# A change to a kernel

A Trainium2 kernel in raw Bass. Each change is traced through the code before it is run; then its result is given, and at the end why.

## The inputs

From the reference program:

~~~python
D_MODEL = 1024
BATCH = 1
SEQ = 256
DEPTH = 1
A_HEADS = 4
A_HEAD_DIM = 128
A_WIDTH = A_HEADS * A_HEAD_DIM
A_CHUNK = 128
B_WIDTH = 512
B_KERNEL = 31
C_HEADS = 8
C_NOPE = 64
C_ROPE = 32
C_QK_DIM = C_NOPE + C_ROPE
C_VDIM = 64
C_Q_RANK = 384
C_KV_RANK = 256
Q_BLOCK = 128
ROPE_THETA = 10000.0
N_BRANCHES = 3
N_EXPERTS = 16
EXPERT_FF = 1536
CAPACITY_FACTOR = 2
EPS = 1e-6
IN_SIZES = (
    A_WIDTH,
    A_WIDTH,
    A_WIDTH,
    A_WIDTH,
    4 * A_HEADS,
    2 * B_WIDTH,
    C_Q_RANK,
    C_KV_RANK,
    C_ROPE,
    N_BRANCHES * D_MODEL,
)
IN_WIDTH = int(sum(IN_SIZES))
IN_OFFSETS = tuple(int(o) for o in np.cumsum(IN_SIZES)[:-1])
DEPTH_2 = 2
N_A = DEPTH_2 // 2
N_B = DEPTH_2 - N_A
CHUNK = 128
D_GATE = D_MODEL
N_GROUPS = 8
GROUP_DIM = D_GATE // N_GROUPS
N_HEADS = 8
HEAD_DIM = 64
V_DIM = 2 * HEAD_DIM
QK_WIDTH = N_HEADS * 2 * HEAD_DIM
V_WIDTH = N_HEADS * V_DIM
D_FF = int(math.ceil(8 * D_MODEL / 3 / 256) * 256)
_drawn_inputs = setup_inputs
def setup_inputs(seed=0):
    out = dict(first_inputs(seed))
    for name, value in second_inputs(seed + 1).items():
        if name != "x":
            out[name + "_2"] = value
    return out
def setup_inputs(seed=0):
    import zlib
    import numpy as np
    out = dict(_drawn_inputs(seed))
    spreads = {}
    factors = {'a_norm_g': 25.452,
     'conv_ln_g': 19.686,
     'conv_ln_b': 19.896,
     'cq_norm_g': 8.0,
     'ckv_norm_g': 8.0,
     'q_norm_g': 8.0,
     'k_norm_g': 5.775,
     'a_v_norm_2': 66.96,
     'b_norm_2': 11.618,
     'b_lambda_2': 6.084,
     'b_subln_2': 95.764,
     'conv_b': 3.9,
     'ffn_norm_g': 8.0,
     'a_b_sp_2': 23.208,
     'ffn_norm_2': 3.753,
     'a_norm_2': 6.074,
     'kv_norm_2': 2.894}
    for name, (base, spread) in spreads.items():
        noise = np.random.default_rng([zlib.crc32(name.encode()), seed]).standard_normal(out[name].shape)
        drawn = base * np.exp(spread * noise) if base else spread * noise
        out[name] = __import__('jax').numpy.asarray(drawn.astype(out[name].dtype))
    for name, factor in factors.items():
        out[name] = (out[name] * factor).astype(out[name].dtype)
    return out
~~~

## The kernel

This version passes the check below. Parts that the changes do not touch are left out, as marked.

~~~python
import math
from contextlib import ExitStack
import concourse.bass as bass
from concourse import mybir
F32 = mybir.dt.float32
F32R = mybir.dt.float32r
ALU = mybir.AluOpType
ACT = mybir.ActivationFunctionType
AX = mybir.AxisListType
P = 128
SEQ = 256
T = SEQ // P
D = 1024
DC = D // P
# ... lines 15 to 24 left out
N_EXP, E_FF = 16, 1536
CAP = 2 * SEQ // N_EXP
# ... lines 27 to 63 left out
class Stream:
    def __init__(self, ctx, nc, name, ring, hi_bufs, lo_bufs, width=2048):
        self.width = width
        self.ring, self.slots, self.hi_bufs, self.lo_bufs = ring, ring.shape[1], hi_bufs, lo_bufs
# ... lines 68 to 72 left out
        self.used = ctx.enter_context(nc.semaphore(f"{name}_used"))
# ... lines 74 to 130 left out
def dense_granule(pe, st, g, outs, hi, lo, k0, n, first, last, turned=None, part=None):
# ... lines 132 to 168 left out
def norm_hi_act(act, m, n, banks, hi, gain, ready, base, some=range(DC)):
# ... lines 170 to 172 left out
def norm_lo_dve(dve, m, n, banks, hi, lo, gain, hi_ready, lo_ready, base, some=range(DC)):
# ... lines 174 to 188 left out
def mixer(nc, m, I):
    with ExitStack() as ctx:
        def sb(name, shape, dt=F32):
            return ctx.enter_context(nc.sbuf_tensor("sb_" + name, shape, dt))
        def sem(name):
            return ctx.enter_context(nc.semaphore(name))
        ring = m.mid[:, :].rearrange("p (s n) -> p s n", s=6)
        st = Stream(ctx, nc, "mix", ring[:, :, :], 5, 5, GRAN)
        st.place_halves(ctx, nc, "mix")
        ps = m.ps
# ... lines 199 to 284 left out
        turns = sb("turns", [P, 2, 4, T, 16])
# ... lines 286 to 310 left out
        gates_ready, fabs_ready, fexp_ready, logl_ready = (sem(s) for s in ("gates_ready", "fabs_ready", "fexp_ready", "logl_ready"))
        logf_ready, fcum_ps, ir_ready, irow_ps, irow_ready = (
            sem(s) for s in ("logf_ready", "fcum_ps", "ir_ready", "irow_ps", "irow_ready"))
        csum_ready, crstd_ready, cnorm_ready, cturn_ps, chi_ready, clo_ready = (
            sem(s) for s in ("csum_ready", "crstd_ready", "cnorm_ready", "cturn_ps", "chi_ready", "clo_ready"))
        pad_ready, sig_ready, u_ready, uturn_ps, upad_ready, conv_step = (
            sem(s) for s in ("pad_ready", "sig_ready", "u_ready", "uturn_ps", "upad_ready", "conv_step"))
        ctok_ps, bvar_ready, brstd_ready, bn_ready, bturn_ps, silu_ready, ybhi, yblo = (
            sem(s) for s in ("ctok_ps", "bvar_ready", "brstd_ready", "bn_ready", "bturn_ps", "silu_ready", "ybhi", "yblo"))
        qsq_ready, ksq_ready, hss_ready, hrs_ready, qrope_ready, krope_ready, kh_ready = (
            sem(s) for s in ("qsq_ready", "ksq_ready", "hss_ready", "hrs_ready", "qrope_ready", "krope_ready", "kh_ready"))
        qk_ps, qkT_ready, ib_ps, mneg_ready, decay_ready, emt_ready, score_ps, amat_ready, amT_ps, amT_ready, h_ps, hsum_ready, hrstd_ready, hn_ready, hturn_ps, yahi, yalo = (
            sem(s) for s in ("qk_ps", "qkT_ready", "ib_ps", "mneg_ready", "decay_ready", "emt_ready", "score_ps",
                             "amat_ready", "amT_ps", "amT_ready", "h_ps", "hsum_ready", "hrstd_ready", "hn_ready",
                             "hturn_ps", "yahi", "yalo"))
        cqk_ps, cT_ready, cs_ps, cmx_ready, cexp_ready, prT_ps, prT_ready, co_ps, otok_ready, cturned_ps, ychi, yclo = (
            sem(s) for s in ("cqk_ps", "cT_ready", "cs_ps", "cmx_ready", "cexp_ready", "prT_ps",
                             "prT_ready", "co_ps", "otok_ready", "cturned_ps", "ychi", "yclo"))
        merged_ready, mturn_ps, xnT_act, xnT_dve, x0_squared, x1_ready = (
            sem(s) for s in ("merged_ready", "mturn_ps", "xnT_act", "xnT_dve", "x0_squared", "x1_ready"))
# ... lines 331 to 430 left out
        def _(sp):
            sp.dma_start(m.x[:, :, :], I["x"][0].rearrange("(t p) d -> p t d", p=P)).then_inc(x_in, 16)
            for g in range(n_gran):
                st.load(sp, g)
                if g == LOOK - 1:
                    first = P + 8
                    sp.dma_start(m.consts[:, first:], I["c_consts"][:, first:]).then_inc(rows_in, 16)
                    sp.dma_start(m.rows[:, :], I["v_rows"]).then_inc(rows_in, 16)
# ... lines 439 to 456 left out
        def _(act):
            first = P + 8
            act.dma_start(m.consts[:, 0:first], I["c_consts"][:, 0:first]).then_inc(const_in, 16)
# ... lines 460 to 473 left out
            for what, v in steps:
                if what == "split":
                    st.split_hi(act, v)
                elif what == "evac" and v not in by_dve:
                    b = zbanks(v)
                    n = blocks[v][0][3]
                    act.wait_ge(st.used, last_gran(v) + 1)
                    if v in ("u0", "u1"):
                        c0 = int(v[1]) * half_w
                        for t in range(T):
                            act.activation(u[:, t, c0:c0 + half_w], ps[:, b[t], half_w:], ACT.Sigmoid,
                                           scale=m.rstd[:, t:t + 1]).then_inc(sig_ready, 1)
                    elif v in ("cq", "ckvg"):
# ... lines 487 to 492 left out
                        for t in range(T):
                            if v == "ckvg":
                                act.activation(amatT[:, t, 0:C_ROPE], ps[:, b[t], C_KVR:N_CKV], ACT.Square,
                                               scale=m.rstd[:, t:t + 1], accum_out=krss[:, t:t + 1])
# ... lines 497 to 538 left out
                elif what == "gate1":
                    act.wait_ge(fabs_ready, 1)
                    act.activation(fexp[:, :], fabs[:, :], ACT.Exp, scale=-1.0).then_inc(fexp_ready, 1)
                    act.wait_ge(fexp_ready, 1)
                    act.activation(fabs[:, :], fexp[:, :], ACT.Ln, bias=1.0).then_inc(logl_ready, 1)
                elif what == "cturn":
                    for c in range(5):
                        act.wait_ge(cturn_ps, 1)
                        gain = (col(m, "cq")[:, c:c + 1] if c < 3 else col(m, "ckv")[:, c - 3:c - 2])
                        act.activation(chi[:, c, :], cslot(c), ACT.Copy, scale=gain).then_inc(chi_ready, 1)
                elif what == "uturn":
                    act.wait_ge(pad_ready, 1)
                    act.wait_ge(uturn_ps, v + 1)
                    for c in (2 * v, 2 * v + 1):
                        act.activation(upad[:, c, B_PAD:B_PAD + SEQ],
                                       ps[:, (SC, SD)[v], (c % 2) * SEQ:(c % 2 + 1) * SEQ],
                                       ACT.Copy).then_inc(upad_ready, 1)
                elif what == "m1":
                    act.wait_ge(qk_ps, v + 1)
                    act.activation(qkT[:, :, :].rearrange("p a s -> p (a s)"), ps[:, SA, :], ACT.Copy).then_inc(qkT_ready, 1)
                elif what == "m1b":
# ... lines 560 to 563 left out
                    act.activation(mstat[:, 2, :], mstat[:, 1, :], ACT.Exp, scale=-1.0).then_inc(emt_ready, 1)
                elif what == "m3":
                    act.wait_ge(amT_ps, v + 1)
                    act.activation(amatT[:, :, :].rearrange("p a s -> p (a s)"), ps[:, SB, :], ACT.Copy).then_inc(amT_ready, 1)
# ... lines 568 to 572 left out
                elif what == "m5":
                    act.wait_ge(hturn_ps, v + 1)
                    act.activation(yhi["a"][:, v, :], ps[:, SA, SEQ:2 * SEQ], ACT.Copy,
                                   scale=col(m, "a_norm")[:, v:v + 1]).then_inc(yahi, 1)
                elif what == "c1":
# ... lines 578 to 580 left out
                    act.activation(cT[:, 1], two(SC)[0:C_QK, :, SEQ:], ACT.Copy, scale=qk_gain[0:C_QK, :]).then_inc(cT_ready, 1)
# ... lines 582 to 589 left out
                elif what == "c3":
                    act.wait_ge(prT_ps, v + 1)
                    act.activation(prT[:, :, :, :].rearrange("p j s q -> p j (s q)"), two(SC), ACT.Copy).then_inc(prT_ready, 1)
                elif what == "c5":
                    act.wait_ge(cturned_ps, v + 1)
                    act.activation(yhi["c"][:, v, :], ps[:, SD, 0:SEQ], ACT.Copy).then_inc(ychi, 1)
                elif what == "b4":
                    act.wait_ge(bturn_ps, 1)
                    act.wait_ge(ctok_ps, 1)
                    for c in range(4):
                        act.activation(silu[:, c, :], ps[:, (SA, SB)[c // 2], (c % 2) * SEQ:(c % 2 + 1) * SEQ], ACT.Silu,
                                       bias=col(m, "ln_b")[:, c:c + 1],
                                       scale=col(m, "ln_g")[:, c:c + 1]).then_inc(silu_ready, 1)
                elif what == "b5":
                    act.wait_ge(st.used, last_gran("gt5") + 1)
                    for c in range(4):
                        act.wait_ge(silu_ready, c + 1)
                        act.activation(yhi["b"][:, c, :], silu[:, c, :], ACT.Copy).then_inc(ybhi, 1)
                elif what == "mturn":
                    for c in range(4 * v, 4 * v + 4):
                        act.wait_ge(mturn_ps, c // 2 + 1)
                        act.activation(xhi[:, c, :], turned_ps(m, [SA, SB, SC, SD], c), ACT.Copy,
                                       scale=0.5).then_inc(xhi_ready, 1)
                elif what == "xturn":
# ... lines 614 to 620 left out
                    for c in (4 * v, 4 * v + 1):
                        act.wait_ge(m.xturn_ps, 4 + c // 2 + 1)
                        act.activation(xnT[:, c, :], turned_ps(m, [SA, SB, SC, SD], c), ACT.Copy,
                                       scale=col(m, "ffn")[:, c:c + 1]).then_inc(xnT_act, 1)
# ... lines 625 to 829 left out
        def _(dve):
# ... lines 831 to 863 left out
            for what, v in steps:
                if what == "split":
                    st.split_lo(dve, v)
                elif what == "evac" and v in ("u0", "u1"):
                    b, j = zbanks(v), int(v[1])
                    dve.wait_ge(st.used, last_gran(v) + 1)
# ... lines 870 to 880 left out
                elif what == "evac" and v in by_dve:
                    b = zbanks(v)
                    dve.wait_ge(st.used, last_gran(v) + 1)
# ... lines 884 to 942 left out
                elif what == "cturn":
                    for c in range(5):
                        dve.wait_ge(chi_ready, min(5, 2 * (c // 2) + 2))
                        gain = (col(m, "cq")[:, c:c + 1] if c < 3 else col(m, "ckv")[:, c - 3:c - 2])
# ... lines 947 to 982 left out
                elif what == "kmul":
# ... lines 984 to 986 left out
                    rs = hrs[:, 1, :, :].unsqueeze(3)
                    nope = kvh[:, :, :, C_ROPE:C_QK]
                    dve.tensor_tensor(nope, nope, rs.to_broadcast([P, T, C_HEADS, C_NOPE]), ALU.mult)
                    dve.tensor_tensor(kvh[:, :, :, 0:C_ROPE], krr[:, :, :].unsqueeze(2).to_broadcast([P, T, C_HEADS, C_ROPE]),
                                      rs.to_broadcast([P, T, C_HEADS, C_ROPE]), ALU.mult).then_inc(kh_ready, 1)
                elif what == "m1":
# ... lines 993 to 995 left out
                    for j, (a, n) in enumerate(parts):
# ... lines 997 to 1005 left out
                elif what == "m2":
                    dve.wait_ge(score_ps, v + 1)
                    dve.wait_ge(emt_ready, v + 1)
                    for j, (a, n) in enumerate(parts):
# ... lines 1010 to 1044 left out
                elif what == "c4":
# ... lines 1046 to 1048 left out
                    dve.tensor_tensor(otok[:, :, :, :], ps[:, SC, 0:SEQ].rearrange("p (t j d) -> p t j d", t=T, j=2),
                                      csm[:, 1, :, :].unsqueeze(3).to_broadcast([P, T, 2, C_V]), ALU.mult).then_inc(otok_ready, 1)
# ... lines 1051 to 1084 left out
        def _(pool):
# ... lines 1086 to 1095 left out
            for what, v in steps:
# ... lines 1097 to 1101 left out
                elif what in ("qss", "kss") and (what, v) != ("qss", 0):
# ... lines 1103 to 1105 left out
                    ins = pool.tensor_tensor(hrs[:, a, :, :].rearrange("p t h -> p (t h)"), hms[:, a, :, :].rearrange("p t h -> p (t h)"),
                                             m.half[:, 0:1].to_broadcast([P, T * C_HEADS]), ALU.pow)
# ... lines 1108 to 1119 left out
            pool.wait_ge(m.sumsq_ready, 2 * T)
            link(pool.tensor_tensor(m.sumsq[:, :], m.sumsq2[:, 0, :], m.sumsq2[:, 1, :], ALU.add))
            norm_pool(pool, m, 1)
FJ = E_FF // (P // CAP)
FB = FJ // P
GK = 2
SLOT = GK * E_FF
RING, RING2, MID = 4, 3, 2
NGU = 8
EARLY = NGU
# ... lines 1130 to 1141 stand in the diff
        room, u = m.ring2, u - RING
    elif u < RING + RING2 + MID:
        room, u = m.mid, u - RING - RING2
    else:
        room, u = m.e_ring, u - RING - RING2 - MID
    return room[:, u * SLOT:(u + 1) * SLOT]
def load_expert(sp, m, I, e, i, unit=None):
    w = I["w_e_gate"] if i < 4 else I["w_e_up"]
# ... lines 1150 to 1160 stand in the diff
    src = I["w_e_down"][0, e, :, :].rearrange("(j p b) n -> p j (b n)", b=FB, p=P)[:, :, b0 * D:(b0 + nb) * D]
    sp.dma_start(expert_unit(m, NGU)[:, b0 * D:(b0 + nb) * D], src[:, 0, :]).then_inc(m.e_landed[NGU + i], 16)
    dst = m.e_ring[:, 0:3 * SLOT].rearrange("p (j n) -> p j n", j=3)[:, :, b0 * D:(b0 + nb) * D]
    sp.dma_start(dst, src[:, 1:, :]).then_inc(m.e_landed[NGU + i], 16)
def load_group(sp, m, I, e, j):
    src = I["w_e_down"][0, e, :, :].rearrange("(j p b) n -> p j (b n)", b=FB, p=P)[:, j, :]
    sp.dma_start(expert_unit(m, NGU + j), src).then_inc(m.e_landed[NGU + j // JP], 16)
def experts(nc, m, I, st):
    with ExitStack() as ctx:
        def sb(name, shape, dt=F32):
            return ctx.enter_context(nc.sbuf_tensor("sb_" + name, shape, dt))
        def sem(name):
            return ctx.enter_context(nc.semaphore(name))
        ps = m.ps
        J = P // CAP
# ... lines 1176 to 1182 stand in the diff
        work, sel, rank = (m.xs[0:N_EXP, 1, i * SEQ:(i + 1) * SEQ] for i in range(3))
        one = const(m, "ones")[0:N_EXP, 0:1].to_broadcast([N_EXP, SEQ])
# ... lines 1185 to 1203 stand in the diff
        gain = col(m, "ffn_pk")
        def by_rows(x):
            return x.rearrange("p (q k) -> p k q", k=DC)
        block = ctx.enter_context(nc.Block())
        @block.sync
        def _(sp):
            def load(e, i):
                sp.wait_ge(used, e * NS + (i + 1 - NS))
                if i < NGU:
                    load_expert(sp, m, I, e, i)
                else:
                    for j in range((i - NGU) * JP, (i - NGU + 1) * JP):
                        load_group(sp, m, I, e, j)
            def load_gate_up(e):
                for i in PAIRS:
                    sp.wait_ge(used, e * NS + (i + 2 - NS))
                    load_pair(sp, m, I, e, i)
                for i in range(len(PAIRS) * 2, NGU):
                    load(e, i)
            load_group(sp, m, I, 0, 1)
# ... lines 1224 to 1232 stand in the diff
                for i in range(NGU, NS):
                    load(e, i)
            load_gate_up(LAST)
            sp.wait_ge(used, LAST * NS)
            for i in range(2):
                load_last_rows(sp, m, I, LAST, i)
        @block.scalar
        def _(act):
            act.wait_ge(smx_ready, 1)
            for t in range(T):
                ins = act.activation(aff[:, t, :], ps[:, LOGIT, t * N_EXP:(t + 1) * N_EXP], ACT.Exp,
                                     bias=smx[:, 1, t:t + 1], scale=m.rstd[:, t:t + 1], accum_out=ssum[:, 0, t:t + 1])
            ins.then_inc(exp_ready, 1)
            for t in range(T):
                act.activation(xn[:, :, t, :], by_rows(m.x[:, t, :]), ACT.Copy, scale=m.rstd[:, t:t + 1]).then_inc(xn_ready, 1)
            def hidden(e):
                act.wait_ge(used, e * NS + 4)
                act.activation(sg[:, :], ps[:, GATE, 0:FJ], ACT.Silu).then_inc(sg_ready, 1)
            def out(e):
                act.wait_ge(g_ps, e + 1)
                act.activation(gs, ps[:, UP, 0:SEQ], ACT.Copy).then_inc(gs_ready, 1)
                act.wait_ge(y0_ps, e + 1)
# ... lines 1255 to 1264 stand in the diff
            hidden(LAST)
        @block.tensor
        def _(pe):
            def start_sum(t, h):
                pe.matmul(ps[:, ACC[2 * t + h], :], m.ident, m.x[:, t, h * BANK:(h + 1) * BANK], start=True, stop=True)
            start_sum(1, 0)
            pe.wait_ge(aff_ready, T)
            for t in range(T):
                mm = pe.transpose(ps[0:N_EXP, AFF, t * P:(t + 1) * P], aff[:, t, :], m.ident)
            mm.then_inc(affT_ps, 1)
            for t, h in ((1, 1), (0, 0), (0, 1)):
                start_sum(t, h)
            for h in range(WARM):
                pe.matmul(ps[:, GATE, :], m.ident, m.x[:, 0, 0:BANK], start=True, stop=True)
            pe.wait_ge(rank_ready, 1)
# ... lines 1280 to 1301 stand in the diff
                        k = (i % 4) * GK + q
                        for j in range(J):
                            mm = pe.matmul(ps[j * CAP:(j + 1) * CAP, GATE if i < 4 else UP, 0:FJ], xgs[:, k, :],
                                           rows[:, q * E_FF + j * FJ:q * E_FF + (j + 1) * FJ],
                                           start=k == 0, stop=k == DC - 1)
                    mm.then_inc(used, 1)
            def out(e):
                pe.wait_ge(h_ready, e + 1)
# ... lines 1310 to 1315 stand in the diff
                mm.then_inc(g_ps, 1)
                pe.wait_ge(hT_ready, e + 1)
                for i in range(NGU, NS):
                    pe.wait_ge(landed[i], e * (16 * JP) + 16 * JP)
                    for h in range(2):
                        for b in range(FB):
                            for q in range(JP):
                                j = (i - NGU) * JP + q
                                mm = pe.matmul(ps[j * CAP:(j + 1) * CAP, DOWN[h], :], hT[:, b, j * CAP:(j + 1) * CAP],
                                               expert_unit(m, NGU + j)[:, b * D + h * BANK:b * D + (h + 1) * BANK],
                                               start=b == 0, stop=b == FB - 1)
                        if i == NS - 1 and h == 0:
                            mm.then_inc(y0_ps, 1)
                    mm.then_inc(used, 1)
                pe.wait_ge(gs_ready, e + 1)
                pe.wait_ge(y_act, e + 1)
                scatter(0)
                pe.wait_ge(y_dve, e + 1)
# ... lines 1334 to 1350 stand in the diff
                out(e)
            hidden(LAST, pairs=PAIRS)
        @block.vector
        def _(dve):
            n_step = [0]
            def link(ins):
                n_step[0] += 1
                ins.then_inc(dve_step, 1)
                dve.wait_ge(dve_step, n_step[0])
            dve.wait_ge(m.rstd_ready, 2)
            link(dve.tensor_reduce(smx[:, 0, :], ps[:, LOGIT, 0:T * N_EXP].rearrange("p (t e) -> p t e", t=T), AX.X, ALU.max))
            dve.scalar_tensor_tensor(smx[:, 1, :], smx[:, 0, :], -1.0, m.rstd[:, :], ALU.mult, ALU.mult).then_inc(smx_ready, 1)
            dve.wait_ge(exp_ready, 1)
            link(dve.reciprocal(ssum[:, 1, :], ssum[:, 0, :]))
            for t in range(T):
                dve.tensor_scalar(aff[:, t, :], aff[:, t, :], ssum[:, 1, t:t + 1], None, ALU.mult).then_inc(aff_ready, 1)
            dve.wait_ge(affT_ps, 1)
            src = ps[0:N_EXP, AFF, 0:SEQ]
            for r in range(CAP // 8):
# ... lines 1370 to 1374 left out
            dve.tensor_tensor(rank[:, :], rank[:, :], sel[:, :], ALU.mult).then_inc(rank_ready, 1)
            dve.wait_ge(rank_ps, 1)
            dve.wait_ge(late_in, 16)
            ranks = [ps[:, RANK, t * N_EXP:(t + 1) * N_EXP] for t in range(T)]
            link(dve.tensor_copy(rank0[:, :], ps[:, RANK, 0:T * N_EXP].rearrange("p (t e) -> p e t", t=T)[:, 0, :]))
            for t in range(T):
                ins = dve.tensor_scalar(hot0[:, t, :], late[:, :], rank0[:, t:t + 1], None, ALU.is_equal)
            ins.then_inc(hot0_ready, 1)
            for t in range(T):
# ... lines 1384 to 1393 stand in the diff
            def hidden(e):
                dve.wait_ge(sg_ready, e + 1)
                dve.wait_ge(used, e * NS + NGU)
                dve.tensor_tensor(hs[:, :], ps[:, UP, 0:FJ], sg[:, :], ALU.mult).then_inc(h_ready, 1)
# ... lines 1398 to 1411 stand in the diff
            hidden(LAST)
        @block.gpsimd
        def _(pool):
            def take_hot(e):
# ... lines 1416 to 1429 stand in the diff
FN = D_FF // FW
FC = FW // P
def second_stream(m, ctx, nc, I):
    st = Stream(ctx, nc, "net", m.ring[:, :].rearrange("p (s n) -> p s n", n=2048), 3, 3)
    at = {}
    def dense(name, w, n0, by_dve=()):
        at[name] = [st.add([(0, 4, BANK, chunks(w, k, 4, n0, BANK))], k in by_dve) for k in (0, 4)]
    def ffn(l):
        gu, down = I["ffn_w_gu_2"][l], I["ffn_w_down_2"][l]
# ... lines 1439 to 1463 left out
def add_to_x(dve, m, st, at, name, banks, h, done=None):
    dve.wait_ge(st.used, at[name][-1] + 1)
# ... lines 1466 to 1470 left out
def gmlp(nc, m, I, st, at, use):
    with ExitStack() as ctx:
        def sb(name, shape, dt=F32):
            return ctx.enter_context(nc.sbuf_tensor("sb_" + name, shape, dt))
        def sem(name):
            return ctx.enter_context(nc.semaphore(name))
        ps = m.ps
        def room(u, n=0):
            return expert_unit(m, u)[:, n:n + 2 * D]
        ut, vt = (room(u).rearrange("p (t d) -> p t d", t=T) for u in (NGU + 1, NGU + 2))
        wsp = room(NGU - 1)[:, 0:D].rearrange("p (q s) -> p q s", q=G_GROUPS)
        gain = room(NGU - 1)[:, D:]
        bst, bmv, bvar, brs = sb("g_bst", [P, T, 2, 6]), sb("g_bmv", [P, T, 2]), sb("g_bvar", [P, T]), sb("g_brs", [P, T])
        tmp = room(NGU + 3).rearrange("p (q t d) -> p q t d", q=G_GROUPS, t=T)
        wsp_in, gain_in, wsp_ready = sem("wsp_in"), sem("gain_in"), sem("wsp_ready")
        z_act, var_ready, rs_ready, v_ready, sp_ps, mix_ready, mixT_ps, mhi, mlo, out_read = (
            sem(s) for s in ("g_z_act", "g_var_ready", "g_rs_ready", "g_v_ready", "sp_ps", "g_mix_ready", "g_mixT_ps",
                             "g_mhi", "g_mlo", "g_out_read"))
        dve_step, tmp_ready = sem("g_dve_step"), sem("g_tmp_ready")
        xhi_ready, xlo_ready = sem("g_xhi_ready"), sem("g_xlo_ready")
        hT_ps, hT_ready, g_ps, gs_ready, y_ps, y_act, y_dve, sum_ps, x_act, x_dve = (
            sem(s) for s in ("g_hT_ps", "g_hT_ready", "g_g_ps", "g_gs_ready", "g_y_ps", "g_y_act", "g_y_dve", "g_sum_ps",
                             "g_x_act", "g_x_dve"))
        GATE, UP, DOWN = 4, 5, (6, 7)
        J = P // CAP
        LAST = N_EXP - 1
        order = ["v0", "v1", "u0", "u1"]
        first = at["v0"][0]
# ... lines 1499 to 1501 left out
        block = ctx.enter_context(nc.Block())
# ... lines 1503 to 1505 left out
        def _(sp):
# ... lines 1507 to 1509 left out
            sp.dma_start(gain[:, :], I["a_v_norm_2"][0].partition_broadcast(P)).then_inc(gain_in, 16)
            for g in range(first + st.slots, last + 1 + st.slots):
                st.load(sp, g)
        @block.scalar
        def _(act):
            def high_half(half):
                for c in range(4 * half, 4 * half + 4):
                    act.wait_ge(mixT_ps, c // 2 + 1)
                    act.activation(m.xhi[:, c, :], turned_ps(m, [0, 1, 2, 3], c), ACT.Copy).then_inc(mhi, 1)
            act.wait_ge(g_ps, 1)
            act.activation(m.gs, ps[:, UP, 0:SEQ], ACT.Copy).then_inc(gs_ready, 1)
            act.wait_ge(y_ps, 1)
            act.activation(m.ysb[:, 0:BANK], ps[:, DOWN[0], :], ACT.Copy).then_inc(y_act, 1)
            st.split_hi(act, first)
            for h in range(2):
                act.wait_ge(sum_ps, T * h + 1)
                act.activation(m.x[:, 0, h * BANK:(h + 1) * BANK], ps[:, h, :], ACT.Copy).then_inc(x_act, 1)
                if h == 0:
                    st.split_hi(act, first + 1)
            norm_hi_act(act, m, use, NB, m.xhi, col(m, "gmlp"), xhi_ready, 0, range(4))
            st.split_hi(act, first + 2)
            norm_hi_act(act, m, use, NB, m.xhi, col(m, "gmlp"), xhi_ready, 0, range(4, DC))
            st.split_hi(act, first + 3)
# ... lines 1533 to 1535 left out
            st.split_hi(act, first + 4)
            st.split_hi(act, first + 5)
            for i, name in enumerate(order):
# ... lines 1539 to 1545 left out
                act.wait_ge(st.used, at[name][-1] + 1)
                for t in range(T):
                    dst = (vt, ut)[i // 2][:, t, (i % 2) * BANK:(i % 2 + 1) * BANK]
                    act.activation(dst, ps[:, zb(i)[t], :], ACT.Gelu_apprx_tanh, scale=m.rstd[:, t:t + 1]).then_inc(z_act, 1)
            for i, g in enumerate(at["go0"] + at["go1"]):
# ... lines 1551 to 1555 left out
        def _(pool):
            pool.wait_ge(wsp_in, 16)
            pool.tensor_tensor(wsp[:, :, :], wsp[:, :, :],
                               const(m, "upto").unsqueeze(1).to_broadcast([P, G_GROUPS, P]), ALU.mult).then_inc(wsp_ready, 1)
# ... lines 1560 to 1567 left out
        def _(pe):
# ... lines 1569 to 1571 left out
            for t in range(T):
                mm = pe.transpose(ps[:, UP, t * P:(t + 1) * P], m.hotgs[:, t, :, :].rearrange("p j c -> p (j c)"), m.ident)
            mm.then_inc(g_ps, 1)
            pe.wait_ge(hT_ready, 1)
            for i, (rows, idle) in enumerate((((0, 1), 6), ((2,), 1))):
                for _ in range(idle):
                    pe.matmul(ps[:, GATE, :], m.ident, m.x[:, 0, 0:BANK], start=True, stop=True)
                pe.wait_ge(m.e_landed[NGU + i], (LAST + 1) * 32)
# ... lines 1580 to 1587 left out
            pe.wait_ge(gs_ready, 1)
# ... lines 1589 to 1641 left out
        def _(dve):
# ... lines 1643 to 1650 left out
            dve.tensor_copy(m.ysb[:, BANK:], ps[:, DOWN[1], :]).then_inc(y_dve, 1)
# ... lines 1652 to 1683 left out
            for half in range(2):
                groups = range(4 * half, 4 * half + 4)
                for q in groups:
                    dve.wait_ge(sp_ps, q // 2 + 1)
                    dve.tensor_tensor(tmp[:, q, :, :], ps[:, 4 + q // 2, (q % 2) * SEQ:(q % 2 + 1) * SEQ].rearrange("p (t d) -> p t d", t=T),
                                      gain[:, q * P:(q + 1) * P].unsqueeze(1).to_broadcast([P, T, P]), ALU.mult).then_inc(tmp_ready, 1)
# ... lines 1690 to 1700 left out
def swiglu(nc, m, I, st, at, l, use, out=None):
    with ExitStack() as ctx:
        def sb(name, shape, dt=F32):
            return ctx.enter_context(nc.sbuf_tensor(f"sb_f{l}_" + name, shape, dt))
        def sem(name):
            return ctx.enter_context(nc.semaphore(f"f{l}_" + name))
        ps = m.ps
# ... lines 1708 to 1710 left out
        xhi_ready, xlo_ready, silu_ready, ft_ready, turn_ps, ahi_ready, alo_ready, sums_ready, x_ready = (
            sem(s) for s in ("xhi_ready", "xlo_ready", "silu_ready", "ft_ready", "turn_ps", "ahi_ready", "alo_ready",
                             "sums_ready", "x_ready"))
        final = out is not None
        if final:
            gain_row, gain_in = sb("gain_row", [P, D]), sem("gain_in")
            y, halves, ends = sb("y", [P, T, D]), sb("halves", [P, T, 2]), sb("ends", [P, T, 2])
            half_sum, scaled, first_done, mean_done, end_ready, y_act, y_dve = (
                sem(s) for s in ("half_sum", "scaled", "first_done", "mean_done", "end_ready", "y_act", "y_dve"))
# ... lines 1720 to 1722 left out
        gain = col(m, f"ffn{l}")
# ... lines 1724 to 1734 left out
        def w_hi(act, i, it):
# ... lines 1736 to 1738 left out
            act.wait_ge(st.used, shift(it, ROUND) + (g - st.hi_bufs + 1))
            act.activation(st.hi[:, g % st.hi_bufs, 0:n], st.ring[:, g % st.slots, 0:n], ACT.Copy).then_inc(st.hi_ready, 1)
# ... lines 1741 to 1759 left out
        def _(sp):
# ... lines 1761 to 1766 left out
            def pieces(i, it):
# ... lines 1768 to 1772 left out
                rows = I["ffn_w_gu_2"][l, k * P:(k + 4) * P, :]
# ... lines 1774 to 1791 left out
        def _(act):
# ... lines 1793 to 1796 left out
            def part(b, it):
                i = gu_index(b)
                for r in range(0 if b else 1, 3 if b else 2):
# ... lines 1800 to 1803 left out
                    if r == 1:
                        act.wait_ge(st.used, shift(it, ROUND) + (g0 + i + 2))
                        for t in range(T):
                            act.activation(sg[:, t, :], ps[:, gu_banks(b)[t], 0:FW], ACT.Silu, scale=m.rstd[:, t:t + 1]).then_inc(silu_ready, 1)
                act.wait_ge(turn_ps, shift(it, BLOCKS) + (b + 1))
                hi = zhi if b == FN - 1 else ahi
                act.activation(hi[:, :, :].rearrange("p c s -> p (c s)"), ps[:, turn_bank(b), :], ACT.Copy).then_inc(ahi_ready, 1)
# ... lines 1811 to 1818 left out
            if final:
                for t in range(T):
                    for h in range(2):
                        act.wait_ge(x_ready, 2 * t + h + 1)
                        act.activation(m.xs[:, t, h * BANK:(h + 1) * BANK], m.x[:, t, h * BANK:(h + 1) * BANK], ACT.Square,
                                       scale=float(D) ** -0.5, accum_out=halves[:, t, h:h + 1]).then_inc(half_sum, 1)
                    act.wait_ge(scaled, 2 * t + 2)
                    act.wait_ge(end_ready, t + 1)
                    act.activation(y[:, t, BANK:], y[:, t, BANK:], ACT.Copy, scale=ends[:, t, 1:2]).then_inc(y_act, 1)
# ... lines 1828 to 1849 left out
        def _(pe):
            turn_tokens(pe, m, m.x, NB)
            def gate_up(b, it, js=(0, 1)):
                for j in js:
# ... lines 1854 to 1863 left out
                    mm.then_inc(st.used, 1)
            def down(b, it):
# ... lines 1866 to 1882 left out
                mm.then_inc(st.used, 1)
# ... lines 1884 to 1904 left out
        def _(dve):
# ... lines 1906 to 1935 left out
            for t in range(T):
                for h in range(2):
                    if 2 * t + h < 3:
                        dve.wait_ge(sums_ready, 2 * t + h + 1)
                    else:
                        dve.wait_ge(st.used, g0 + n_gran)
# ... lines 1942 to 1957 left out
def diff_attention(nc, m, I, st, at, use):
    with ExitStack() as ctx:
        def sb(name, shape, dt=F32):
            return ctx.enter_context(nc.sbuf_tensor("sb_" + name, shape, dt))
        def sem(name):
            return ctx.enter_context(nc.semaphore(name))
        ps = m.ps
# ... lines 1965 to 1983 left out
        xhi_ready, xlo_ready, z_act, dist_in, lam_in, dve_step, pool_step = (
            sem(s) for s in ("d_xhi_ready", "d_xlo_ready", "d_z_act", "d_dist_in", "d_lam_in", "d_dve_step", "d_pool_step"))
        lsum_ready, lexp_ready, lam_ready = sem("lsum_ready"), sem("lexp_ready"), sem("lam_ready")
        bias_ready, qk_ps, qkT_ready, s_ps, mx_ready, e_ready, a_ready, aT_ps, aT_ready, o_ps, osum_ready, ors_ready, on_ready, oT_ps, ohi, olo = (
            sem(s) for s in ("bias_ready", "d_qk_ps", "d_qkT_ready", "s_ps", "d_mx_ready", "e_ready", "a_ready", "aT_ps",
# ... lines 1989 to 1995 left out
        first, last = at["q0"][0], at["o1"][-1]
        look = 2
        NB = [4, 5, 6, 7]
        QK, S, AO = 4, (5, 6), 7
        SCALE = float(D_DIM) ** -0.5
# ... lines 2001 to 2016 left out
        def _(act):
            def evac(name):
                act.wait_ge(st.used, at[name][-1] + 1)
                for t in range(T):
                    dst = {"q": qt, "k": kt, "w": vt}[name[0]][:, t, int(name[1]) * BANK:(int(name[1]) + 1) * BANK]
                    act.activation(dst, ps[:, zb(name)[t], :], ACT.Copy, scale=m.rstd[:, t:t + 1]).then_inc(z_act, 1)
            for b in range(4):
                act.wait_ge(m.xturn_ps, 4 * use + b + 1)
                for hi, name in ((m.xhi, "bq"), (khi, "kv")):
                    for c in (2 * b, 2 * b + 1):
                        act.activation(hi[:, c, :], turned_ps(m, NB, c), ACT.Copy,
                                       scale=col(m, name)[:, c:c + 1]).then_inc(xhi_ready, 1)
# ... lines 2029 to 2039 left out
            for s in range(D_HEADS + 1):
                if s < D_HEADS:
# ... lines 2042 to 2044 left out
                    act.activation(qkT[:, :, :].rearrange("p a s -> p (a s)"), ps[:, QK, :], ACT.Copy).then_inc(qkT_ready, 1)
                if s >= 1:
                    act.wait_ge(aT_ps, s)
                    act.activation(eT[:, :], ps[:, S[0], 0:3 * P], ACT.Copy).then_inc(aT_ready, 1)
# ... lines 2049 to 2052 left out
                if s >= 1:
                    act.wait_ge(o_ps, s)
                    for t in range(T):
                        act.activation(on[:, t, :], ps[:, AO, t * P:(t + 1) * P], ACT.Square,
                                       scale=sm[:, (s - 1) % 2, 4 + t:5 + t], accum_out=ost[:, 0, t:t + 1]).then_inc(osum_ready, 1)
                if s < D_HEADS:
                    act.wait_ge(mx_ready, s + 1)
                    for i in range(2):
                        for t in range(T):
                            act.activation(e[:, i, spans[t]], e[:, i, spans[t]], ACT.Exp, bias=mx[:, 1, 2 * i + t:2 * i + t + 1],
                                           scale=SCALE, accum_out=sm[:, s % 2, 2 * i + t:2 * i + t + 1]).then_inc(e_ready, 1)
                if s >= 1:
                    act.wait_ge(oT_ps, s)
                    act.activation(yhi[:, s - 1, :], ps[:, AO, SEQ:], ACT.Copy, scale=sub[:, 0:1]).then_inc(ohi, 1)
# ... lines 2067 to 2155 left out
        def _(dve):
# ... lines 2157 to 2178 left out
            st.split_lo(dve, first + splits[0][0])
            for s in range(D_HEADS + 1):
# ... lines 2181 to 2208 left out
                for g in splits[s] if s >= 1 else splits[0][1:]:
                    st.split_lo(dve, first + g)
            for h in range(2):
                add_to_x(dve, m, st, at, f"o{h}", zb(f"o{h}"), h)
def program(nc, I, out):
    m = Shared()
    with ExitStack() as ctx:
        def sb(name, shape, dt=F32):
            return ctx.enter_context(nc.sbuf_tensor("sb_" + name, shape, dt))
        def sem(name):
            return ctx.enter_context(nc.semaphore(name))
        m.ps = ctx.enter_context(nc.psum_tensor("ps", [P, 8, BANK], F32))
        m.x, m.xs = sb("x", [P, T, D]), sb("xs", [P, T, D])
        m.sumsq, m.meansq, m.rstd = sb("sumsq", [P, T]), sb("meansq", [P, T]), sb("rstd", [P, T])
        m.consts, m.cols, m.rows = sb("consts", [P, N_CONSTS]), sb("cols", [P, N_COLS]), sb("rows", [P, N_ROWS])
        m.ident, m.half = const(m, "ident"), const(m, "half")
        m.sumsq_ready, m.meansq_ready, m.rstd_ready = sem("sumsq_ready"), sem("meansq_ready"), sem("rstd_ready")
        m.wr, m.wr_in, m.logits_ps = sb("wr", [P, DC, N_EXP]), sem("wr_in"), sem("logits_ps")
        m.sumsq2, m.warm = sb("sumsq2", [P, 2, T]), sb("warm", [P, 1])
        m.xturn_ps, m.out_done = sem("xturn_ps"), sem("out_done")
        m.ring = sb("ring", [P, RING * SLOT])
        m.e_landed = [sem(f"e_landed{i}") for i in range(NS)]
        m.mid = sb("mid", [P, MID * SLOT])
        st, at = second_stream(m, ctx, nc, I)
        with ExitStack() as late:
            def room(name, *shape):
                return late.enter_context(nc.sbuf_tensor("sb_" + name, [P, *shape], F32, side="right"))
# ... lines 2236 to 2242 stand in the diff
                m.gs, m.ysb = m.consts[:, a:a + SEQ], m.xs[:, 1, :]
                experts(nc, m, I, st)
            m.xhi, m.xlo = sb("xhi2", [P, DC, SEQ], F32R), sb("xlo2", [P, DC, SEQ], F32R)
            st.place_halves(ctx, nc, "net")
            gmlp(nc, m, I, st, at, 2)
        swiglu(nc, m, I, st, at, 0, 3)
        diff_attention(nc, m, I, st, at, 4)
        swiglu(nc, m, I, st, at, 1, 5, out)
_INS = ["x", "w_in", "w_a_out", "w_b_out", "w_uq", "w_ukv", "w_c_out", "w_out", "w_router", "w_e_gate", "w_e_up",
        "w_e_down", "a_w_in_2", "a_v_norm_2", "a_w_out_2", "ffn_w_gu_2", "ffn_w_down_2", "kv_w_2",
        "b_w_q_2", "b_w_o_2", "final_norm_2"]
def constants():
# ... lines 2255 to 2269 left out
    late = np.concatenate([dist, z[:, :CAP] + np.arange(1, CAP + 1)], 1)
# ... lines 2271 to 2273 left out
def arrays_of(inputs):
# ... lines 2275 to 2283 left out
    rows = {"b_if": f["b_if"], "q_g": f["q_norm_g"], "k_g": f["k_norm_g"]}
# ... lines 2285 to 2287 left out
    line = np.concatenate([rows[n].reshape(-1) for n in ROWS])
# ... lines 2289 to 2298 left out
    I = {n: nc.dram_tensor(n, a.shape, mybir.dt.from_np(a.dtype), kind="ExternalInput").ap() for n, a in arrays.items()}
# ... lines 2300 to 2302 left out
~~~

## The check

Each version is built for the chip and then run in the instruction-level simulator with its race detector on. The run must end, and the outputs must be finite and agree with the reference within bounds. A version can fail by a data race, a semaphore race, a deadlock, NaN or inf, wrong values, a read of memory that it has not written, or a refusal by the build. The simulator fills memory that was never written with NaN and refuses most reads of bytes that still belong to an earlier tile.

## Change 1, to the kernel above

~~~diff
--- before.py
+++ after.py
@@ -1130,12 +1130,12 @@
 JP = 2
 NS = NGU + (P // CAP) // JP
 PAIRS = (0, 2, 4)
-SPARE = NGU + P // CAP
-LOGIT, AFF, RANK, FIRST = 0, 6, 7, 5
+SPARE, SPARES = NGU + P // CAP, 2
+LOGIT, AFF, RANK = 0, 6, 7
 WARM = 4
 def expert_unit(m, u):
-    if u == SPARE:
-        return m.spare[:, :]
+    if u >= SPARE:
+        return m.spare[:, (u - SPARE) * SLOT:(u - SPARE + 1) * SLOT]
     if u < RING:
         room = m.ring
     elif u < RING + RING2:
@@ -1150,11 +1150,11 @@
     r = (i % 4) * SLOT
     src = w[0, e, :, :].rearrange("(p k) n -> p (k n)", p=P)[:, r:r + SLOT]
     sp.dma_start(expert_unit(m, i if unit is None else unit), src).then_inc(m.e_landed[i], 16)
-def load_pair(sp, m, I, e, i):
+def load_pair(sp, m, I, e, i, spare=False):
     w = I["w_e_gate"] if i < 4 else I["w_e_up"]
     r = (i % 4) * SLOT
     src = w[0, e, :, :].rearrange("(p k) n -> p (k n)", p=P)[:, r:r + 2 * SLOT]
-    room, u = (m.ring, i) if i < RING else (m.ring2, i - RING)
+    room, u = (m.spare, 0) if spare else (m.ring, i) if i < RING else (m.ring2, i - RING)
     sp.dma_start(room[:, u * SLOT:(u + 2) * SLOT], src).then_inc(m.e_landed[i], 16)
 def load_last_rows(sp, m, I, e, i):
     b0, nb = ((0, FB - 1), (FB - 1, 1))[i]
@@ -1176,7 +1176,7 @@
         ACC = (0, 1, 2, 3)
         GATE, UP, DOWN = 4, 5, (6, 7)
         LAST = N_EXP - 1
-        xgT = sb("xgT", [P, DC, N_EXP * CAP])
+        xn = sb("xn", [P, DC, T, P])
         late = m.rows[:, 0:CAP]
         smx, ssum = sb("smx", [P, 2, T]), sb("ssum", [P, 2, T])
         aff = sb("aff", [P, T, N_EXP])
@@ -1185,19 +1185,16 @@
         top8 = sb("top8", [N_EXP, CAP // 8, 8])
         rank0, hot0 = sb("rank0", [P, T]), sb("hot0", [P, T, CAP])
         hot = sb("hot", [P, T, N_EXP, CAP])
-        xn = xgT[:, 0:DC // 2, :].rearrange("p a n -> p (a n)").rearrange("p (k t q) -> p k t q", k=DC, t=T)
-        turns = (4, 5, 6, 7, 3, 2, 1, 0)
         hotg = m.xs[:, 0, :].rearrange("p (t e c) -> p t e c", t=T, e=N_EXP)
         at = CONSTS["causal"][0]
         xgs = m.consts[:, at:at + DC * CAP].rearrange("p (k c) -> p k c", k=DC)
         hotgs, sg, hs, hT, gs, ysb = m.hotgs, m.sg, m.sg, m.hT, m.gs, m.ysb
         late_in = sem("late_in")
         landed = m.e_landed
-        smx_ready, exp_ready, aff_ready, affT_ps, rank_ready, rank_ps, hot0_ready, first_ps, hot_ready, hotg_ready, xn_ready = (
+        smx_ready, exp_ready, aff_ready, affT_ps, rank_ready, rank_ps, hot0_ready, gather_ps, hot_ready, hotg_ready, xn_ready = (
             sem(s) for s in ("smx_ready", "exp_ready", "aff_ready", "affT_ps", "rank_ready", "rank_ps", "hot0_ready", "first_ps",
                              "hot_ready", "hotg_ready", "xn_ready"))
         dve_step = sem("e_dve_step")
-        gather_ps, xg_act, xg_dve = sem("gather_ps"), sem("xg_act"), sem("xg_dve")
         used, xgs_ready, hotgs_ready, g_ps, gs_ready, sg_ready, h_ready, hT_ps, hT_ready, y0_ps, y_act, y_dve, scattered = (
             sem(s) for s in ("e_used", "xgs_ready", "hotgs_ready", "g_ps", "gs_ready", "sg_ready", "h_ready", "hT_ps", "hT_ready",
                              "y0_ps", "y_act", "y_dve", "scattered"))
@@ -1224,9 +1221,9 @@
             sp.dma_start(late[:, :], I["c_late"][:, 3 * P:]).then_inc(late_in, 16)
             for j in range(2, J):
                 load_group(sp, m, I, 0, j)
-            load_expert(sp, m, I, 1, 0, SPARE)
+            load_pair(sp, m, I, 1, 0, True)
             sp.sem_clear(m.mixer_sems)
-            for i in range(1, NS):
+            for i in range(2, NS):
                 load(1, i)
             with sp.Fori(2, LAST) as e:
                 load_gate_up(e)
@@ -1255,10 +1252,6 @@
                 act.activation(ysb[:, 0:BANK], ps[:, DOWN[0], :], ACT.Copy).then_inc(y_act, 1)
             hidden(0)
             out(0)
-            for n in range(0, DC, 2):
-                c = turns[n]
-                act.wait_ge(gather_ps, n + 1)
-                act.activation(xgT[:, c, CAP:], ps[:, DOWN[n % 2], CAP:], ACT.Copy, scale=gain[:, c:c + 1]).then_inc(xg_act, 1)
             with act.Fori(1, LAST) as e:
                 hidden(e)
                 out(e)
@@ -1280,22 +1273,24 @@
             for t in range(T):
                 mm = pe.transpose(ps[:, RANK, t * N_EXP:(t + 1) * N_EXP], rank[:, t * P:(t + 1) * P], m.ident[0:N_EXP, 0:N_EXP])
             mm.then_inc(rank_ps, 1)
-            pe.wait_ge(hot0_ready, 1)
+            def gather(e):
+                pe.wait_ge(hot0_ready, e + 1)
+                for c in range(DC):
+                    for t in range(T):
+                        mm = pe.matmul(ps[:, UP, SEQ + c * CAP:SEQ + (c + 1) * CAP], xn[:, c, t, :], hot0[:, t, :],
+                                       start=t == 0, stop=t == T - 1)
+                mm.then_inc(gather_ps, 1)
             pe.wait_ge(xn_ready, T)
-            for c in range(DC):
-                for t in range(T):
-                    mm = pe.matmul(ps[:, FIRST, c * CAP:(c + 1) * CAP], xn[:, c, t, :], hot0[:, t, :],
-                                   start=t == 0, stop=t == T - 1)
-            mm.then_inc(first_ps, 1)
+            gather(0)
             def scatter(h):
                 for t in range(T):
                     mm = pe.matmul(ps[:, ACC[2 * t + h], :], gs[:, t * P:(t + 1) * P], ysb[:, h * BANK:(h + 1) * BANK],
                                    start=False, stop=True, skip_group_check=True)
                 mm.then_inc(scattered, 1)
-            def hidden(e, first=0, pairs=()):
+            def hidden(e, pairs=(), spare=()):
                 pe.wait_ge(xgs_ready, e + 1)
                 for i in range(NGU):
-                    rows = expert_unit(m, i if i else first)
+                    rows = expert_unit(m, SPARE + i if i in spare else i)
                     if i - 1 not in pairs:
                         pe.wait_ge(landed[i], e * 16 + 16)
                     for q in range(GK):
@@ -1310,6 +1305,7 @@
                 for b in range(FB):
                     mm = pe.transpose(ps[:, GATE, b * P:(b + 1) * P], hs[:, :].rearrange("c (p b) -> c b p", b=FB)[:, b, :], m.ident)
                 mm.then_inc(hT_ps, 1)
+                gather(e + 1)
                 pe.wait_ge(hotgs_ready, e + 1)
                 for t in range(T):
                     mm = pe.transpose(ps[:, UP, t * P:(t + 1) * P], hotgs[:, t, :, :].rearrange("p j c -> p (j c)"), m.ident)
@@ -1334,17 +1330,7 @@
                 scatter(1)
             hidden(0)
             out(0)
-            pe.wait_ge(hot_ready, 1)
-            for n, c in enumerate(turns):
-                if n >= 2:
-                    pe.wait_ge((xg_act, xg_dve)[n % 2], n // 2)
-                for t in range(T):
-                    mm = pe.matmul(ps[:, DOWN[n % 2], CAP:], xn[:, c, t, :],
-                                   hot[:, t, 1:, :].rearrange("p e c -> p (e c)"), start=t == 0, stop=t == T - 1)
-                mm.then_inc(gather_ps, 1)
-            pe.wait_ge(xg_act, DC // 2)
-            pe.wait_ge(xg_dve, DC // 2)
-            hidden(1, SPARE)
+            hidden(1, (0,), (0, 1))
             out(1)
             with pe.Fori(2, LAST) as e:
                 hidden(e, pairs=PAIRS)
@@ -1384,10 +1370,12 @@
                 ins = dve.tensor_tensor(hot[:, t, :, :], ranks[t].unsqueeze(2).to_broadcast([P, N_EXP, CAP]),
                                         late[:, :].unsqueeze(1).to_broadcast([P, N_EXP, CAP]), ALU.is_equal)
             ins.then_inc(hot_ready, 1)
+            def take_gathered():
+                dve.tensor_tensor(xgs[:, :, :], ps[:, UP, SEQ:].rearrange("p (k c) -> p k c", k=DC),
+                                  gain.unsqueeze(2).to_broadcast([P, DC, CAP]), ALU.mult).then_inc(xgs_ready, 1)
             dve.wait_ge(hot_ready, 1)
-            dve.wait_ge(first_ps, 1)
-            dve.tensor_tensor(xgs[:, :, :], ps[:, FIRST, 0:DC * CAP].rearrange("p (k c) -> p k c", k=DC),
-                              gain.unsqueeze(2).to_broadcast([P, DC, CAP]), ALU.mult).then_inc(xgs_ready, 1)
+            dve.wait_ge(gather_ps, 1)
+            take_gathered()
             for t in range(T):
                 dve.tensor_tensor(hotg[:, t, :, :], hot[:, t, :, :], aff[:, t, :].unsqueeze(2).to_broadcast([P, N_EXP, CAP]),
                                   ALU.mult).then_inc(hotg_ready, 1)
@@ -1398,14 +1386,12 @@
             def out(e):
                 dve.wait_ge(hT_ps, e + 1)
                 dve.tensor_copy(hT[:, :, :].rearrange("p b c -> p (b c)"), ps[:, GATE, 0:FJ]).then_inc(hT_ready, 1)
+                dve.wait_ge(g_ps, e + 1)
+                take_gathered()
                 dve.wait_ge(used, e * NS + NS)
                 dve.tensor_copy(ysb[:, BANK:], ps[:, DOWN[1], :]).then_inc(y_dve, 1)
             hidden(0)
             out(0)
-            for n in range(1, DC, 2):
-                c = turns[n]
-                dve.wait_ge(gather_ps, n + 1)
-                dve.tensor_scalar(xgT[:, c, CAP:], ps[:, DOWN[n % 2], CAP:], gain[:, c:c + 1], None, ALU.mult).then_inc(xg_dve, 1)
             with dve.Fori(1, LAST) as e:
                 hidden(e)
                 out(e)
@@ -1416,14 +1402,12 @@
                 pool.tensor_copy(hotgs[:, :, :, :],
                                  hotg[:, :, bass.ds(e, 1), :].to_broadcast([P, T, J, CAP])).then_inc(hotgs_ready, 1)
             def take_next(e):
-                pool.wait_ge(used, e * NS + NGU)
-                pool.tensor_copy(xgs[:, :, :], xgT[:, :, bass.ds((e + 1) * CAP, CAP)]).then_inc(xgs_ready, 1)
+                pool.wait_ge(gather_ps, e + 1)
+                pool.tensor_copy(hot0[:, :, :].unsqueeze(2), hot[:, :, bass.ds(e + 1, 1), :]).then_inc(hot0_ready, 1)
                 pool.wait_ge(g_ps, e + 1)
                 take_hot(e + 1)
             pool.wait_ge(hotg_ready, T)
             take_hot(0)
-            pool.wait_ge(xg_act, DC // 2)
-            pool.wait_ge(xg_dve, DC // 2)
             with pool.Fori(0, N_EXP - 1) as e:
                 take_next(e)
 FW = 256
@@ -2236,7 +2220,7 @@
             with ExitStack() as first:
                 m.ring2 = first.enter_context(nc.sbuf_tensor("sb_ring2", [P, RING2 * SLOT], F32))
                 mixer(nc, m, I)
-                m.spare = first.enter_context(nc.sbuf_tensor("sb_spare", [P, SLOT], F32))
+                m.spare = first.enter_context(nc.sbuf_tensor("sb_spare", [P, SPARES * SLOT], F32))
                 m.e_ring = room("e_ring", (SPARE - RING - RING2 - MID) * SLOT)
                 m.hotgs, m.sg, m.hT = room("hotgs", T, P // CAP, CAP), room("sg", FJ), room("hT", FB, P)
                 a = CONSTS["anti"][0]
~~~

### Trace

1. Hunks in order.
 - Constants: `SPARES = 2`, `FIRST` (bank 5) dropped. `expert_unit` maps units 12 and 13 into `m.spare`.
 - `load_pair` gains `spare`: two slots of `m.spare`, increment on `e_landed[i]` alone.
 - Buffers: `xgT` [P,8,512] goes; `xn` [P,8,2,128] becomes its own tensor; `turns` goes.
 - Semaphores: `gather_ps` takes the place of `first_ps`; `xg_act` and `xg_dve` go.
 - SP: expert 1's units 0 and 1 come by one pair DMA; single loads start at 2.
 - ACT and DVE: the `xgT` evacuation goes. DVE gains `take_gathered()`, reading bank UP=5, columns 256..511, into `xgs`.
 - PE: `gather(e)` into UP 256..511; `gather(e + 1)` in `out(e)`; `hidden(1, (0,), (0, 1))`.
 - Pool: `take_next` copies `hot` into `hot0` instead of `xgT` into `xgs`.
 - `sb_spare` doubles.

2. Space. SLOT is 2*1536 = 3072 words, 12288 bytes. `xgT` frees 8*512*4 = 16384; `xn` takes 8*2*128*4 = 8192; the spare grows by 12288. Net growth is 4096. The large items are ring 49152, ring2 36864, mid 24576, spare 24576, e_ring 36864, `x` and `xs` 16384, `xn` 8192, `hot` 4096, and `hotgs`, `sg`, `hT` 4096, together 204800. Against about 208 KiB = 212992, 8192 remain for consts, cols, rows, `wr` (512) and small tiles. `N_CONSTS`, `N_COLS` and `N_ROWS` are not printed, so the total cannot be finished. Nothing printed shows an overflow.

3. Spare units. Does any wait miss the second slot? The pair DMA writes `m.spare[:, 0:2*SLOT]` and adds 16 to `e_landed[0]`, taking it from 16 to 32. `hidden(1, (0,), (0, 1))` waits at i=0 for 1*16+16 = 32. At i=1, `i - 1` = 0 is in `pairs`, so `landed[1]`, left at 16, is not waited for. Units read are 12 and 13, in bounds. `hidden(e, pairs=PAIRS)` never waits for `landed[1]` either. For expert 2, `load_pair` at i=0 waits for used >= 20+2-10 = 12, past both units of expert 1, and ring units 0 and 1 were last read by expert 0. `load(1, 2)` waits for used >= 3, correct for unit 2. Closed.

4. `xn`. ACT writes both t before `xn_ready` reaches 2, and PE waits `xn_ready, T` before `gather(0)`. The buffer no longer shares bytes with `xgT`, so keeping it live for all gathers is safe. Each matmul takes lhsT [128,128], rhs [128,32] and output [128,32], which is legal.

5. `hot0` hand-over. DVE raises `hot0_ready` to 1; `gather(0)` makes `gather_ps` 1. Pool e=0 waits for gather_ps >= 1, copies hot column 1, and `hot0_ready` becomes 2. `out(0)` calls `gather(1)`, which waits for 2. At e=7 pool waits for 8, copies column 8, and raises `hot0_ready` to 9; `gather(8)` waits for 9. At the last trip, e=14, pool waits for 15, copies column 15, and `gather(15)` waits for 16. `hot` itself is complete before pool starts, since `hotg_ready` follows DVE's `hot_ready` wait. The views are [P,T,1,CAP] on both sides, and both lie in SBUF, as GpSimd requires.

6. Can that chain lock? Pool in trip e-1 waits for g_ps >= e before it issues `take_hot(e)`, and PE has raised that in `out(e-1)`. Pool then needs gather_ps >= e+1, raised in the same `out(e-1)` before its g_ps. So `hot0` is ready well before `out(e)`. DVE in `out(e)` waits for hT_ps, then g_ps; PE reaches g_ps without needing anything DVE does after `hT_ready`. No cycle.

7. `xgs`. DVE writes it once at the start and once in each `out(e)`, e = 0..14: 16 increments, and `hidden(15)` waits for 16. Is hidden(e) still reading `xgs` when it is overwritten? DVE's `hidden(e)` first waited for `used >= e*NS + NGU`, after all eight gate and up units. Closed.

8. Columns of bank 5. The up product uses UP 0:384 (FJ = 1536/4), so it overlaps the gather columns 256..511. DVE reads UP 0:384 before `h_ready`, and PE's `out(e)` waits for that before gathering. `hidden(e+1)` rewrites UP only after `xgs_ready >= e+2`, raised by the gathered read, and after `gs_ready` from `out(e)`. Each c-group opens and closes before the next, so clearing the bank's written bits loses no sum; the data of earlier groups stay.

9. Bank 5 between PE and DVE. The new `dve.wait_ge(g_ps, e + 1)` holds the gathered read until the hotgs transposes into UP 0:256 are finished. Thus no PE write meets the DVE read.

10. Bank 5 between ACT and DVE. ACT's `out(e)` runs `act.wait_ge(g_ps, e + 1)` and then reads `ps[:, UP, 0:SEQ]`, all 128 partitions. DVE's `out(e)` runs `dve.wait_ge(g_ps, e + 1)` and then reads `ps[:, UP, SEQ:]`, also all 128 partitions. Does anything order the two? DVE never waits for `gs_ready`; only PE does. ACT never waits for `xgs_ready`. Both engines are released by the same increment. For e=0, DVE has only the `hT` copy before its wait, and PE performs a gather of 16 matmuls plus two transposes after `hT_ps`, so DVE may well be parked at g_ps together with ACT. The same holds in every later trip.

11. Do two reads matter? The columns are disjoint and no bytes conflict. The Trainium skill's PSUM page says that a ScalarE read and a VectorE read of one bank and 32-partition quadrant collide even at disjoint columns, and that the readers mostly get wrong data. The passing kernel behaves as if this counts: in "cturn", DVE waits for `chi_ready` at `min(5, 2 * (c // 2) + 2)`, past the pair rather than the single chunk its own operand needs. The removed code also gave ACT and DVE separate banks through `DOWN[n % 2]`. The old `out(e)` had no DVE access to UP. This suspicion stays open to the failure.

12. The first `take_gathered()` follows `gather_ps >= 1`, when ACT has no read of UP pending; its first is after g_ps. That instance is clean, so the collision first appears in `out(0)`.

13. Forecast. Waits, counts, shapes and the spare pair close. The unfinished space sum is a lesser risk. The fault met first is the unordered ACT and DVE read of PSUM bank 5 in `out(0)`, repeated for each expert through 14; it is a bank conflict released by one semaphore value. The remaining doubt is whether the detector counts two reads of different columns as a conflict.

Verdict before the run: it fails with a data race (chance of passing: 34 in 100).

### Result

The version failed with a data race.

~~~text
PsumBankConflict: PSUM bank conflict (core 0): Activation READ(ps) and the earlier DVE READ(ps) both use PSUM bank 5, partitions 0-31, and nothing orders them: the earlier instruction is DVE instruction #469 and engine Activation is only synchronized with DVE instructions through #467.
Prior Instruction I-3814 : DVE TensorTensor wait:S[g_ps]>=1 out=[dt.float32@sb_consts_set+520:[[1096, 128], [1, 256]]] in=[dt.float32@ps_set+2816:[[4096, 128], [1, 256]], dt.float32@sb_cols_set+161:[[220, 128], [1, 8], [0, 32]]] op=AluOpType.mult  update:S[xgs_ready]++1
Current Instruction I-3226 : ACT Activation wait:S[g_ps]>=1 out=[dt.float32@sb_consts_set+776:[[1096, 128], [1, 256]]] in=[dt.float32@ps_set+2560:[[4096, 128], [1, 256]], 0, 1, 0] func=ActivationFunctionType.Copy  update:S[gs_ready]++1
~~~

## Trying a fix

Step 10 found this fault. The message shows DVE instruction #469 reading UP columns 256..511 and ACT reading columns 0..255, both released by g_ps >= 1, with no order between them. DVE has to wait for ACT's completed read, which `gs_ready` already counts.

~~~diff
--- before.py
+++ after.py
@@ -1387,5 +1387,5 @@
                 dve.wait_ge(hT_ps, e + 1)
                 dve.tensor_copy(hT[:, :, :].rearrange("p b c -> p (b c)"), ps[:, GATE, 0:FJ]).then_inc(hT_ready, 1)
-                dve.wait_ge(g_ps, e + 1)
+                dve.wait_ge(gs_ready, e + 1)
                 take_gathered()
                 dve.wait_ge(used, e * NS + NS)
~~~

ACT raises `gs_ready` to e+1 after its own g_ps wait and its read of UP, so the new wait orders DVE behind both ACT and PE. ACT needs nothing from DVE between g_ps and `gs_ready`, so no cycle arises. The next ACT read follows `xgs_ready` through PE. The remaining risks are a hidden second fault and the space total, which the run reaching this instruction makes slight. Chance of passing: 89 in 100.

The patched version passed the check.

The run confirms, in the simulator and not on a chip, that waiting for `gs_ready` removes the conflict and leaves no other failure. It cures the fault: either read could have gone first, but some order was needed. The overlap of the two bank 5 reads is given up, and no part of the change is. The code shows a mirror place: ACT's `gs` copy could wait for `xgs_ready` at e + 2 instead.

## Why change 1 failed

The rule that decides the case is from the Trainium skill's PSUM page: two engines that access one bank and 32-partition quadrant at the same time collide, reads against reads and disjoint columns included. In the passing kernel DVE's `out(e)` read only GATE and DOWN[1], which kept it off bank 5 at that point.

A chip would be harmed where the reads overlap: that page measured a collision error for ScalarE-read with VectorE-read, with mostly wrong data in the readers.

The trace in hindsight. The forecast was right. Steps 10 and 11 decided it, and step 12 placed the first collision in `out(0)`, where the run found it.

Step 2 rested on unprinted widths and stayed unfinished; the run got past the build, so space did not stop it. The doubt in step 13, whether two reads of different columns count, is settled: they do. The patched version keeps the doubled spare, the pair load and the `hot0` chain, and its pass bears out steps 3, 5 and 6 in the simulator. No second fault showed.

To carry over. When a change gives an engine a new read or write in a PSUM bank and 32-partition quadrant that another engine also reads or writes, whatever the columns, check that some wait or chain of waits orders the two accesses with each other. Two waits released by one increment of a producer's semaphore order each engine after the producer, but do not order the two engines' next accesses with each other.
